# A change to a kernel

A Trainium2 kernel in Tile for eight cores. Each change is traced through the code before it is run; then its result is given, and at the end why.

## The inputs

From the reference program:

~~~python
D_MODEL = 1024
BATCH = 1
SEQ = 512
DEPTH = 1
PLE_DIM = 256
HEAD_DIM = 64
BRANCH_WIDTH = D_MODEL // 2
N_BRANCHES = 3
NSA_HEADS = BRANCH_WIDTH // HEAD_DIM
NSA_KV_GROUPS = 2
NSA_HPG = NSA_HEADS // NSA_KV_GROUPS
NSA_KV_WIDTH = NSA_KV_GROUPS * HEAD_DIM
NSA_GATE_WIDTH = 3 * NSA_HEADS
CMP_BLOCK = 32
CMP_STRIDE = 16
CMP_HIDDEN = 2 * HEAD_DIM
SEL_BLOCK = 64
SEL_TOPK = 16
WINDOW = 512
Q_BLOCK = 128
SG_GROUPS = 8
SG_CHUNK = 128
RWKV_HEADS = BRANCH_WIDTH // HEAD_DIM
DECAY_LORA = 64
AAA_LORA = 64
RK_SHIFT_WIDTH = 3 * BRANCH_WIDTH + DECAY_LORA + AAA_LORA
IN_SIZES = (BRANCH_WIDTH, 6 * NSA_KV_WIDTH, NSA_GATE_WIDTH, BRANCH_WIDTH,
            BRANCH_WIDTH, BRANCH_WIDTH, BRANCH_WIDTH,
            RK_SHIFT_WIDTH, BRANCH_WIDTH, N_BRANCHES * D_MODEL)
N_IN = 7 * BRANCH_WIDTH + 6 * NSA_KV_WIDTH + NSA_GATE_WIDTH + RK_SHIFT_WIDTH + N_BRANCHES * D_MODEL
NORM_EPS = 1e-6
LN_EPS = 1e-5
GN_EPS = 64e-5
MASK_NEG = -1e30
FORCE_BONUS = 1e4
~~~

The reference program's inputs, by name, type and shape, before any split over the cores:

~~~text
x: bfloat16 [1, 512, 1024]
p: bfloat16 [1, 1, 512, 256]
norm_g: bfloat16 [1, 1024]
w_in: bfloat16 [1, 1024, 9112]
cmp_w1: bfloat16 [1, 2, 32, 64, 128]
cmp_w2: bfloat16 [1, 2, 128, 64]
cmp_pe: bfloat16 [1, 2, 32, 64]
sg_ln_g: bfloat16 [1, 512]
sg_ln_b: bfloat16 [1, 512]
sg_w: bfloat16 [1, 8, 128, 128]
sg_b: bfloat16 [1, 8, 128]
rk_mu: bfloat16 [1, 1664]
rk_w0: bfloat16 [1, 512]
rk_w2: bfloat16 [1, 64, 512]
rk_a0: bfloat16 [1, 512]
rk_a2: bfloat16 [1, 64, 512]
rk_kk: bfloat16 [1, 8, 64]
rk_ka: bfloat16 [1, 8, 64]
rk_rk: bfloat16 [1, 8, 64]
rk_lnx_g: bfloat16 [1, 512]
rk_lnx_b: bfloat16 [1, 512]
w_branch: bfloat16 [1, 3, 512, 1024]
w_o: bfloat16 [1, 1024, 1024]
ple_norm_g: bfloat16 [1, 1024]
w_ple_gate: bfloat16 [1, 1024, 1024]
w_ple_proj: bfloat16 [1, 256, 1024]
final_norm_g: bfloat16 [1024]
~~~

## The kernel

This version passes the check below. Parts that the changes do not touch are left out, as marked.

~~~python
import concourse.bass as bass
from concourse import mybir
AF = mybir.ActivationFunctionType
ALU = mybir.AluOpType
AX = mybir.AxisListType
BF = mybir.dt.bfloat16
F32 = mybir.dt.float32
I8 = mybir.dt.int8
U8 = mybir.dt.uint8
GROUP = [list(range(8))]
E_OFF = 38.8
HALF_RATE = 0.5 * 0.6065306597126334
def input_shard_spec():
    ax = ("core_a", "core_b", "hbm")
    return {
        "sg_w": (None, ax, None, None),
        "sg_b": (None, ax, None),
        "rk_kk": (None, ax, None),
        "rk_ka": (None, ax, None),
        "rk_rk": (None, ax, None),
        "rk_w0": (None, ax),
        "rk_a0": (None, ax),
        "rk_w2": (None, None, ax),
        "rk_a2": (None, None, ax),
        "sg_ln_g": (None, ax),
        "sg_ln_b": (None, ax),
        "rk_lnx_g": (None, ax),
        "rk_lnx_b": (None, ax),
        "p": (None, None, ax, None),
    }
def kernel(tc, ins, outs):
    nc = tc.nc
    V, S, T, G = nc.vector, nc.scalar, nc.tensor, nc.gpsimd
    out = outs[0]
    W = ins["w_in"][0].rearrange("(a p) c -> p a c", p=128)
    with tc.sbuf_pool(name="sb", bufs=1) as sb, tc.sbuf_pool(name="rot", bufs=2) as rot, tc.psum_pool(name="ps", bufs=8) as pp:
        share = dict(x_sb="q1", wB2="q1", hT="q2", allf="q2", w1="q3", wG0="q3", wT="q4", wG1="q4", thw="f1", pgs="f1")
        for a, b in (("t0", "mA"), ("t1", "ksq"), ("t2", "Gm"), ("x1g", "Kk"), ("sq1", "tha"), ("Xp", "thl"), ("tg", "BKT"),
                     ("ug", "rkk"), ("X2t", "mV"), ("sq2", "mK"), ("X2g", "mR"), ("N10", "L20"), ("N11", "L21"), ("N20", "L40"), ("N21", "L41")):
            share[a] = share[b] = "s_" + a
        def sbt(name, shape, dt=BF):
            if name in share:
                return sb.tile(shape, dt, name=name, tag=share[name])
            return sb.tile(shape, dt, name=name)
        cnt = [0]
        def ps(shape, dt=F32):
            cnt[0] += 1
            return pp.tile(shape, dt, name=f"ps{cnt[0]}", tag="ps")
        x_sb = sbt("x_sb", [128, 4, 1024])
        xv = ins["x"][0].rearrange("(a p) c -> p a c", p=128)
        vinA = sbt("vinA", [8, 128])
        for i in range(4):
            nc.sync.dma_start(x_sb[:, i, :], xv[:, i, :])
            if i == 0:
                nc.scalar.dma_start(vinA[:], ins["norm_g"][0].rearrange("(a p) -> a p", p=128))
        ident = sbt("ident", [128, 128])
        G.memset(ident[:], 1.0)
        G.affine_select(ident[:], ident[:], [[1, 128]], ALU.is_equal, 0.0, base=0, channel_multiplier=-1)
        identf = sbt("identf", [128, 128], F32)
        G.tensor_copy(identf[:], ident[:])
        nhalf = sbt("nhalf", [128, 8], F32)
        G.memset(nhalf[:], -0.5)
        gpid = nc.gpsimd.partition_id()
        warm = sbt("warm", [1, 2], F32)
        S.activation(warm[:], nhalf[0:1, 0:2], AF.Exp)
        NB = 9
        vinB = sbt("vinB", [NB, 128])
        mu = ins["rk_mu"][0]
        def dup(src):
            return src.unsqueeze(0).broadcast_to([2, 64]).unsqueeze(0)
        def row(r):
            return vinB[r:r + 1, :].rearrange("a (d c) -> a d c", d=2)
        nc.scalar.dma_start(vinB[0:1, :], mu[1536:1664].unsqueeze(0))
        nc.scalar.dma_start(row(4), dup(ins["rk_w0"][0]))
        nc.scalar.dma_start(row(5), dup(ins["rk_a0"][0]))
        for i, o in ((1, 512), (2, 0), (3, 1024)):
            G.dma_start(row(i), dup(mu[bass.ds(o + gpid * 64, 64)]))
        lw2 = sbt("lw2", [128, 2, 64])
        def wload(dst, off, idx=None):
            nc.sync.dma_start(dst, W[:, :, bass.ds(off + (pid if idx is None else idx) * 64, 64)])
        wA = sbt("wA", [128, 8, 128])
        nc.sync.dma_start(wA[:], W[:, :, 4888:5016])
        pid = nc.sync.partition_id()
        grp = pid // 4
# ... lines 85 to 96 left out
        wT = sbt("wT", [128, 8, 452])
# ... lines 98 to 113 left out
        sgw = sbt("sgw", [128, 128])
        nc.sync.dma_start(sgw[:], ins["sg_w"][0, 0])
        sgb_in = sbt("sgb_in", [1, 128])
        nc.sync.dma_start(sgb_in[:], ins["sg_b"][0])
        pe_in = sbt("pe_in", [32, 2, 64])
        nc.sync.dma_start(pe_in[:], ins["cmp_pe"][0].rearrange("v l d -> l v d"))
        w2c = sbt("w2c", [128, 2, 64])
        nc.sync.dma_start(w2c[:], ins["cmp_w2"][0].rearrange("v h d -> h v d"))
        rows = sbt("rows", [128, 4, 64])
        for i, n in enumerate(("sg_ln_g", "sg_ln_b", "rk_lnx_g", "rk_lnx_b")):
            nc.sync.dma_start(rows[:, i, :], ins[n][0].partition_broadcast(128))
        w1 = sbt("w1", [128, 32, 128])
        for v in range(2):
            nc.sync.dma_start(w1[v * 64:(v + 1) * 64], ins["cmp_w1"][0, v].rearrange("l d h -> d l h"))
        wM = sbt("wM", [128, 8, 384])
        nc.sync.dma_start(wM[:], W[:, :, bass.ds(5528 + pid * 384, 384)])
        p_in = sbt("p_in", [64, 256])
        nc.sync.dma_start(p_in[:], ins["p"][0, 0])
        xo_in = sbt("xo_in", [64, 1024])
        nc.sync.dma_start(xo_in[:], ins["x"][0, bass.ds(pid * 64, 64), :])
        wPP = sbt("wPP", [128, 2, 1024])
        nc.sync.dma_start(wPP[:], ins["w_ple_proj"][0].rearrange("(a p) c -> p a c", p=128))
        wB = [sbt(f"wB{n}", [128, 4, 1024]) for n in range(3)]
        wO = sbt("wO", [128, 8, 1024])
        def pieces(dst, src, n):
            v = src.rearrange("(r p) c -> p r c", p=128)
            return [nc.sync.dma_start(dst[:, r:r + 1, :], v[:, r:r + 1, :]) for r in range(n)]
        def wbload(n):
            return pieces(wB[n], ins["w_branch"][0, n], 4)
        wbload(1)
        wbload(2)
        late_loads = pieces(wO, ins["w_o"][0], 8) + wbload(0)
        wG = [sbt(f"wG{h}", [128, 4, 1024]) for h in range(2)]
        for h in range(2):
            late_loads += pieces(wG[h], ins["w_ple_gate"][0, h * 512:(h + 1) * 512], 4)
        def behind(dma, inst):
            info = mybir.DependencyInfo(mybir.DependencyClass.Sync, mybir.DependencyReason.DATA)
            tc.add_manual_dep(dma.ins, inst.ins.name, info, reason="bulk load behind the statistics exchange")
        vinC = sbt("vinC", [16, 128])
        nc.sync.dma_start(vinC[0:8, :], ins["ple_norm_g"][0].rearrange("(a p) -> a p", p=128))
        nc.sync.dma_start(vinC[8:16, :], ins["final_norm_g"].rearrange("(a p) -> a p", p=128))
        cst = sbt("cst", [128, 4], F32)
        V.memset(cst[:, 0:1], E_OFF)
        V.memset(cst[:, 1:2], -E_OFF)
        ones = sbt("ones", [128, 128])
        V.memset(ones[:], 1.0)
        onesf = sbt("onesf", [128, 128], F32)
        V.memset(onesf[:], 1.0)
        e2 = sbt("e2", [128, 4, 130])
        V.memset(e2[:, :, 0:2], float(2.718281828459045 ** E_OFF))
        zeros = sbt("zeros", [128, 512])
        V.memset(zeros[:], 0.0)
        twoI = sbt("twoI", [128, 128])
        masks = sbt("masks", [128, 2, 128], I8)
# ... lines 168 to 173 left out
        def pool_consts():
# ... lines 175 to 190 left out
            G.affine_select(cmp_ok[:], cmp_ok[:], [[128, 4], [-16, 32]], ALU.is_ge, 0.0, base=-31, channel_multiplier=1)
        ms = tc.manual_schedule(engines={mybir.EngineType.PE, mybir.EngineType.Activation, mybir.EngineType.DVE, mybir.EngineType.Pool})
        ms.__enter__()
        normg = sbt("normg", [128, 8], F32)
        png = ps([128, 8], BF)
        T.transpose(png[:], vinA[:], ident[0:8, 0:8])
        V.tensor_copy(normg[:], png[:])
        ssum = sbt("ssum", [128, 4], F32)
        rstd = sbt("rstd", [128, 4], F32)
        diag = sbt("diag", [128, 4, 128])
        hT = sbt("hT", [128, 8, 512])
        ssb = sbt("ssb", [128, 4], F32)
        def warm_pe(n, width=512):
            pw = ps([128, 512])
            for _ in range(n):
                T.matmul(pw[:, 0:width], zeros[:, 0:128], zeros[:, 0:width], start=True, stop=True)
        warm_pe(12)
        for g in range(2):
            for i in (2 * g, 2 * g + 1):
                junk = rot.tile([128, 1024], BF, name=f"junk{i}", tag="junk")
# ... lines 211 to 248 left out
        def proj(pj, w, parts, lo=0, hi=8):
            m = min(w.shape[2], 128)
            for a in range(lo, hi):
                for o in range(0, parts, m):
                    T.matmul(pj[o:o + m, :], w[:, a, :], hT[:, a, :], start=a == 0, stop=a == 7, skip_group_check=True)
        def mix_a(name, col, pj, parts):
            tmp = rot.tile([128, 520], BF, name=name + "_t", tag="mixt")
            V.memset(tmp[0:parts, 7:8], 0.0)
            S.activation(tmp[0:parts, 8:520], pj[0:parts, :], AF.Copy, scale=vec[0:parts, col:col + 1])
            return tmp
        def mix_b(name, col, pj, tmp, parts):
            res = sbt(name, [128, 512])
            V.scalar_tensor_tensor(res[0:parts, :], pj[0:parts, :], omu[0:parts, col:col + 1], tmp[0:parts, 7:519], ALU.mult, ALU.add)
            return res
        def mm(dst, lhs, rhs):
            T.matmul(dst, lhs, rhs, start=True, stop=True)
        def rowb(i):
            return rows[:, i, :].unsqueeze(1).broadcast_to([128, 4, 64])
        tht = sbt("tht", [128, 4, 195], F32)
        sil = sbt("sil", [128, 4, 192])
# ... lines 269 to 277 left out
        def send(n):
            with tc.collective(replica_groups=GROUP, shared_outs=[yr[n][:]], sems=1) as cc:
                (recv,) = cc.sems
                inc = cc.remote_dma_broadcast_einops(yr[n][0:64, 1:9, :], ysend[n][0:64], remote_sem=recv, rearrange="R p S f -> S p R f")
                inc += cc.remote_dma_broadcast_einops(yr[n][64:128, 0:8, :], ysend[n][64:128], remote_sem=recv, rearrange="R p S f -> S p R f")
                cc.wait_inc(recv, inc, acquire=[yr[n][:]])
        def turn(n, y):
            p = ps([128, 4, 128], BF)
            for i in range(4):
                for h in range(2):
                    T.transpose(p[h * 64:(h + 1) * 64, i, :], y[:, i, :], ident[:])
            o = ysend[n][:].rearrange("p (a s) f -> p a (s f)", s=2)
            S.copy(o[:, 0:2], p[:, 0:2])
            V.tensor_copy(o[:, 2:4], p[:, 2:4])
        def bft(name):
            return sbt(name, [128, 8, 64])
        tl = {}
        mgv = mgr[:].rearrange("p r (m f) -> p (r m) f", m=3)
        def tail_x():
            pxo = ps([128, 8, 64], BF)
            for j in range(8):
                T.transpose(pxo[:, j, :], xo_in[:, j * 128:(j + 1) * 128], ident[0:64, 0:64])
            tl["xoT"] = bft("xoT")
            S.copy(tl["xoT"][:], pxo[:])
            ppt = ps([128, 4, 64], BF)
            for k in range(2):
                T.transpose(ppt[:, k, :], p_in[:, k * 128:(k + 1) * 128], ident[0:64, 0:64])
            T.transpose(ppt[:, 2, 0:16], vinC[:], ident[0:16, 0:16])
            tl["pT"] = sbt("pT", [128, 2, 64])
            V.tensor_copy(tl["pT"][:], ppt[:, 0:2, :])
            tl["vecC"] = sbt("vecC", [128, 16], F32)
            V.tensor_copy(tl["vecC"][:], ppt[:, 2, 0:16])
        def tail_ple():
            ppp = ps([128, 8, 64])
            for j in range(8):
                for k in range(2):
                    T.matmul(ppp[:, j, :], wPP[:, k, j * 128:(j + 1) * 128], tl["pT"][:, k, :], start=k == 0, stop=k == 1)
            tl["ple"] = bft("ple")
            S.copy(tl["ple"][:], ppp[:])
        def pX_init():
            tl["pX"] = [ps([128, 4, 64]) for h in range(2)]
            for h in range(2):
                T.matmul(tl["pX"][h][:], twoI[:], tl["xoT"][:, 4 * h:4 * h + 4, :], start=True, stop=False, skip_group_check=True)
        def zmm(n, h):
            if h == 0:
                tl["z", n] = ps([128, 8, 64])
            for j in range(4 * h, 4 * h + 4):
                for r in range(4):
                    T.matmul(tl["z", n][:, j, :], wB[n][:, r, j * 128:(j + 1) * 128], yr[n][:, 2 * r + 1, :], start=r == 0, stop=r == 3)
        def zgate(n, h):
            if h == 0:
                tl["t", n] = bft(f"t{n}")
            q = slice(4 * h, 4 * h + 4)
            V.scalar_tensor_tensor(tl["t", n][:, q], mgv[:, 8 * n + 4 * h:8 * n + 4 * h + 4, :], 1.0, tl["z", n][:, q], ALU.add, ALU.mult)
        def omm(n, h, last=False):
            for j in range(8):
                for k in range(4 * h, 4 * h + 4):
                    T.matmul(tl["pX"][j // 4][:, j % 4, :], wO[:, k, j * 128:(j + 1) * 128], tl["t", n][:, k, :], start=False, stop=last and k == 7, skip_group_check=True)
        def background():
            stats = sbt("stats", [128, 4, 6], F32)
            mv_st = sbt("mv_st", [128, 4, 2], F32)
            st_all = sbt("st_all", [128, 8, 8], F32)
            def tok_evac(i, pt):
                V.bn_stats(stats[:, i, :], pt[:, 64:128])
                S.activation(tht[:, i, :], pt[:, 256:451], AF.Tanh, scale=0.5)
                V.bn_aggr(mv_st[:, i, :], stats[:, i, :])
                S.copy(tv[:, i, :], pt[:, 0:128])
                V.scalar_tensor_tensor(sil[:, i, :], tht[:, i, 0:192], 1.0, pt[:, 256:448], ALU.add, ALU.mult)
                return S.copy(vx[:, i, :, 0:64], pt[:, 128:256].rearrange("p (b f) -> p b f", b=2))
            prev = None
            for i in range(4):
                pt = ps([128, 452])
                for h in range(4):
                    for a in range(2 * h, 2 * h + 2):
                        T.matmul(pt[:, 0:451], hT[:, a, i * 128:(i + 1) * 128], wT[:, a, 0:451], start=a == 0, stop=a == 7)
                    if h == 1 and prev is not None:
                        tok_evac(i - 1, prev)
                    yield
                prev = pt
            ppe = ps([128, 32], BF)
            for v in range(2):
                T.transpose(ppe[v * 64:(v + 1) * 64, :], pe_in[:, v, :], ident[0:32, 0:32])
            pc = ps([128, 512])
            proj(pc, wC, 128, 0, 2)
# ... lines 362 to 366 left out
            with tc.collective(replica_groups=GROUP, shared_outs=[st_all[:]], sems=1) as cc:
                (recv,) = cc.sems
                inc = cc.remote_dma_broadcast_einops(st_all[:], mv_st[:].rearrange("p a b -> p (a b)"), remote_sem=recv, repeat="R p f -> S p R f")
                cc.wait_inc(recv, inc, acquire=[st_all[:]])
            V.tensor_scalar(hsil[:], sil[:, :, 128:192], 0.5, None, ALU.mult)
            peT = sbt("peT", [128, 2, 16])
# ... lines 373 to 453 left out
            def score(b, i):
                lo, hi = b * 64, (b + 1) * 64
                n = (i + 1) * 128
                sc = sc_t[b, i] = ps([128, 512])
                T.matmul(sc[:, 0:n], qT[lo:hi, i * 128:(i + 1) * 128], kT[lo:hi, 0:n], start=True, stop=False, skip_group_check=True)
                T.matmul(sc[:, n - 128:n], ident[:], mask_neg[:], start=False, stop=True, skip_group_check=True)
                V.reduce_max(mx[:, b, i:i + 1], sc[:, 0:n], axis=AX.X)
                V.tensor_scalar(nmx[:, b, i:i + 1], mx[:, b, i:i + 1], -0.125, None, ALU.mult)
            def expo(b, i):
                n = (i + 1) * 128
                pr = pr_t[b, i] = rot.tile([128, 512], BF, name=f"pr{b}{i}", tag="pr")
                S.activation(pr[:, 0:n], sc_t[b, i][:, 0:n], AF.Exp, bias=nmx[:, b, i:i + 1], scale=0.125)
            def trans(b, i):
                ptr = ps([128, 4, 128], BF)
                for k in range(i + 1):
                    T.transpose(ptr[:, k, :], pr_t[b, i][:, k * 128:(k + 1) * 128], ident[:])
                prT = prT_t[b, i] = rot.tile([128, 4, 128], BF, name=f"prT{b}{i}", tag="prT")
                if (b + i) % 2 == 0:
                    S.copy(prT[:, 0:i + 1, :], ptr[:, 0:i + 1, :])
                else:
                    V.tensor_copy(prT[:, 0:i + 1, :], ptr[:, 0:i + 1, :])
            def av(b, i):
                if pos[b] is None:
                    pos[b] = ps([128, 4, 66])
                for k in range(i + 1):
                    T.matmul(pos[b][:, i, 0:65], prT_t[b, i][:, k, :], vx[:, k, b, 0:65], start=k == 0, stop=k == i)
            mg = sbt("mg", [128, 8, 3, 64])
            pms = {}
            def mg_mm(m, h):
                if h == 0:
                    pms[m] = ps([128, 512])
                for a in range(4 * h, 4 * h + 4):
                    T.matmul(pms[m][:], wM[:, a, m * 128:(m + 1) * 128], hT[:, a, :], start=a == 0, stop=a == 7)
            def mg_ev(m):
                S.activation(mg[:, :, m, :], pms[m][:].rearrange("p (s f) -> p s f", s=8), AF.Tanh, scale=0.5)
            hids = []
            def cmp_a():
                for v in range(2):
                    hth = sbt(f"hth{v}", [128, 31], F32)
                    S.activation(hth[:], phs[v][:, 0:31], AF.Tanh, scale=0.5)
                    hh = sbt(f"hh{v}", [128, 31], F32)
                    V.scalar_tensor_tensor(hh[:], hth[:], 1.0, phs[v][:, 0:31], ALU.add, ALU.mult)
                    hid = sbt(f"hid{v}", [128, 31])
                    V.tensor_scalar(hid[:], hh[:], 0.5, None, ALU.mult)
                    hids.append(hid)
            kv = {}
            def cmp_b():
                pkc = ps([64, 32])
                mm(pkc[:, 0:31], w2c[:, 0, :], hids[0][:])
                kcmp = kv["k"] = sbt("kcmp", [64, 31])
                V.tensor_copy(kcmp[:], pkc[:, 0:31])
                pvc = ps([31, 64])
                mm(pvc[:], hids[1][:], w2c[:, 1, :])
                vcmp = kv["v"] = sbt("vcmp", [31, 64])
                S.copy(vcmp[:], pvc[:])
# ... lines 509 to 520 left out
            def cmp_d():
                V.reduce_sum(rsum[:, 0, :], kv["p"][:], axis=AX.X)
                pcb = kv["pb"] = sbt("pcb", [128, 4, 31])
                V.tensor_tensor(pcb[:], kv["p"][:], cmp_ok[:, :, 0:31], ALU.mult)
            def cmp_e():
                pct = ps([31, 4, 128], BF)
                for i in range(4):
                    T.transpose(pct[:, i, :], kv["pb"][:, i, :], ident[:])
                pcT = kv["pT"] = sbt("pcT", [31, 4, 128])
                V.tensor_copy(pcT[:], pct[:])
            def cmp_f():
                poc = kv["o"] = ps([128, 4, 64])
                for i in range(4):
                    mm(poc[:, i, :], kv["pT"][:, i, :], kv["v"][:])
            def sg_out():
                pmx = kv["mx"] = ps([128, 4, 64])
                mm(pmx[:], sgwT[:], vn[:])
            def sg_out2():
                V.scalar_tensor_tensor(y1[:], kv["mx"][:], sgb[:], usg[:], ALU.add, ALU.mult)
# ... lines 540 to 543 left out
            def rb(b):
                return rinv[:, b, :].unsqueeze(2).broadcast_to([128, 4, 64])
            def gate_b(b):
                V.reciprocal(rinv[:, b, :], rsum[:, b, :])
                V.tensor_tensor(rinv[:, b, :], rinv[:, b, :], gates[:, :, b], ALU.mult)
            def cmp_g():
                gate_b(0)
                V.tensor_tensor(oc[:], kv["o"][:], rb(0), ALU.mult)
            def sel_out():
                V.tensor_copy(rsum[:, 1, :], pos[0][:, :, 64])
                gate_b(1)
                V.tensor_tensor(o0[:, 0], pos[0][:, :, 0:64], rb(1), ALU.mult)
                V.tensor_tensor(oc[:], oc[:], o0[:, 0], ALU.add)
            V.tensor_scalar(gates[:], tht[:, :, 192:195], 0.25, 0.25, ALU.mult, ALU.add)
            order = [(b, 3 - i) for b in range(2) for i in range(4)]
            def send_mg():
                mg_ev(2)
                with tc.collective(replica_groups=GROUP, shared_outs=[mgr[:]], sems=1) as cc:
                    (recv,) = cc.sems
                    inc = cc.remote_dma_broadcast_einops(mgr[:], mg[:].rearrange("p s m f -> p s (m f)"), remote_sem=recv, rearrange="R p S f -> S p R f")
                    cc.wait_inc(recv, inc, acquire=[mgr[:]])
            def MG(m, h):
                return lambda: mg_mm(m, h)
# ... lines 567 to 577 left out
                for f in extra[t][:1]:
                    f()
                if 0 <= t - 3 < 8:
                    av(*order[t - 3])
                for f in extra[t][1:]:
                    f()
                yield
            V.tensor_copy(rsum[:, 2, :], pos[1][:, :, 64])
            gate_b(2)
            V.tensor_tensor(o0[:, 1], pos[1][:, :, 0:64], rb(2), ALU.mult)
            V.tensor_tensor(o0[:, 1], oc[:], o0[:, 1], ALU.add)
            V.tensor_tensor(y0[:], o0[:, 1], sil[:, :, 0:64], ALU.mult)
            for h in range(2):
                zgate(1, h)
            omm(1, 0)
            omm(1, 1)
            turn(0, y0)
            send(0)
            for h in range(2):
                zgate(2, h)
            omm(2, 0)
            omm(2, 1)
            yield
        bgen = background()
        def bg(n=1):
            for _ in range(n):
                next(bgen, None)
        pj = ps([128, 512])
        proj(pj, wA, 128)
        tmp = mix_a("mA", 0, pj, 128)
        mA = mix_b("mA", 0, pj, tmp, 128)
        pj = ps([128, 512])
        proj(pj, wK, 128)
        thl = sbt("thl", [64, 512])
        S.activation(thl[:], mA[0:64, :], AF.Tanh)
        tmp = mix_a("mK", 1, pj, 128)
        mK = mix_b("mK", 1, pj, tmp, 128)
        pW = ps([128, 512])
        mm(pW[:], lw2[0:64].rearrange("p d c -> p (d c)"), thl[:])
        pA = ps([128, 512])
        mm(pA[:], lw2[64:128].rearrange("p d c -> p (d c)"), mA[64:128, :])
        thw = sbt("thw", [128, 512], F32)
        S.activation(thw[:], pW[:], AF.Tanh, bias=hb[:, 0:1], scale=0.5)
        tha = sbt("tha", [128, 512])
        S.activation(tha[:], pA[:], AF.Tanh, bias=hb[:, 1:2], scale=0.5)
        pjV = ps([128, 512])
        proj(pjV, wV, 64)
        ksq = sbt("ksq", [64, 512])
        S.activation(ksq[:], mK[0:64, :], AF.Square, scale=vec[0:64, 6:7])
        pn = ps([128, 4])
        for c in range(4):
            mm(pn[:, c:c + 1], ksq[:, c * 128:(c + 1) * 128], ones[0:64, 0:1])
        cs = sbt("cs", [128, 4, 128], F32)
        e3 = sbt("e3", [128, 4, 128])
        eT = sbt("eT", [64, 4], F32)
        def scan(c):
            V.tensor_tensor_scan(cs[:, c, :], onesf[:], thw[:, c * 128:(c + 1) * 128], 0.0, ALU.add, ALU.add)
        def exps(g):
            q = slice(2 * g, 2 * g + 2)
            S.activation(e3[:, q], cs[:, q], AF.Exp, bias=cst[:, 1:2], scale=HALF_RATE)
            S.activation(e2[:, q, 2:130], cs[:, q], AF.Exp, bias=cst[:, 0:1], scale=-HALF_RATE)
        Kk = sbt("Kk", [128, 512])
        V.tensor_scalar(Kk[:], mK[:], vec[:, 6:7], None, ALU.mult)
        scan(0)
        scan(1)
# ... lines 643 to 655 left out
        Gm = sbt("Gm", [128, 512])
        V.tensor_scalar(Gm[:], tha[:], gs[:, 0:1], gs[:, 1:2], ALU.mult, ALU.add)
        KN = sbt("KN", [128, 512])
# ... lines 659 to 662 left out
        BK = sbt("BK", [128, 4, 128])
        AR = sbt("AR", [128, 4, 2, 128])
# ... lines 665 to 673 left out
        def gt(name, w=128):
            return [sbt(f"{name}{g}", [128, 2, w]) for g in range(2)]
        RHS, Loff, LakT, A1T, A2T, A3T, TT = (gt(n) for n in ("RHS", "Loff", "LakT", "A1T", "A2T", "A3T", "TT"))
        L8, X0, X1, X2, WU, N4T = (gt(n) for n in ("L8", "X0", "X1", "X2", "WU", "N4T"))
# ... lines 678 to 680 left out
        BKT = sbt("BKT", [128, 4, 128])
        VT = sbt("VT", [128, 4, 64])
# ... lines 683 to 686 left out
        GR = range(2)
        def front(g):
            q = slice(2 * g, 2 * g + 2)
            pL = ps([128, 2, 2, 128])
            for c in range(2):
                mm(pL[:, 0, c, :], BK[0:64, 2 * g + c, :], AR[0:64, 2 * g + c, 0, :])
            for c in range(2):
                mm(pL[:, 1, c, :], AR[0:64, 2 * g + c, 0, :], BK[0:64, 2 * g + c, :])
            V.copy_predicated(LTd[:, q], mu8[:, 0, :].unsqueeze(1).broadcast_to([128, 2, 128]), pL[:, 0])
            V.copy_predicated(Ld[:, q], mu8[:, 1, :].unsqueeze(1).broadcast_to([128, 2, 128]), pL[:, 1])
            S.copy(Lraw[g][:], pL[:, 1])
            G.tensor_tensor(A1T[g][:], LTd[:, q], idb2, ALU.add)
            for c in range(2):
                G.affine_select(Loff[g][:, c, :], Lraw[g][:, c, :], [[-16, 8], [0, 16]], ALU.is_ge, 0.0, base=-16, channel_multiplier=1)
        def s1(g):
            p = ps([128, 2, 2, 128])
            for c in range(2):
                cc = 2 * g + c
                mm(p[:, 0, c, :], LTd[:, cc, :], Ld[:, cc, :])
                mm(p[:, 1, c, :], Ld[:, cc, :], LTd[:, cc, :])
            S.copy(L2[g][:], p[:])
        def s2(g):
            p = ps([128, 2, 2, 128])
            for c in range(2):
                mm(p[:, 0, c, :], L2[g][:, 1, c, :], L2[g][:, 0, c, :])
                mm(p[:, 1, c, :], L2[g][:, 0, c, :], L2[g][:, 1, c, :])
            S.copy(L4[g][:], p[:])
            p = ps([128, 2, 128])
            for c in range(2):
                mm(p[:, c, :], L2[g][:, 0, c, :], A1T[g][:, c, :])
            V.tensor_tensor(A2T[g][:], p[:], A1T[g][:], ALU.add)
        def s3(g):
            p = ps([128, 2, 2, 128])
            for c in range(2):
                mm(p[:, 0, c, :], L4[g][:, 1, c, :], L4[g][:, 0, c, :])
                mm(p[:, 1, c, :], L4[g][:, 0, c, :], A2T[g][:, c, :])
            S.copy(L8[g][:], p[:, 0])
            V.tensor_tensor(A3T[g][:], p[:, 1], A2T[g][:], ALU.add)
        def s4(g):
            p = ps([128, 2, 128])
            for c in range(2):
                mm(p[:, c, :], L8[g][:, c, :], A3T[g][:, c, :])
            V.tensor_tensor(TT[g][:], p[:], A3T[g][:], ALU.add)
        def s5(g):
            p = ps([128, 2, 2, 128])
            for c in range(2):
                mm(p[:, 0, c, :], TT[g][:, c, :], Loff[g][:, c, :])
                mm(p[:, 1, c, :], Loff[g][:, c, :], TT[g][:, c, :])
            N1[g] = sbt(f"N1{g}", [128, 2, 2, 128])
            S.copy(N1[g][:], p[:])
            p = ps([128, 2, 128])
            for c in range(2):
                mm(p[:, c, :], TT[g][:, c, :], RHS[g][:, c, :])
            V.tensor_copy(X0[g][:], p[:])
        def s6(g):
            p = ps([128, 2, 2, 128])
            for c in range(2):
                mm(p[:, 0, c, :], N1[g][:, 1, c, :], N1[g][:, 0, c, :])
                mm(p[:, 1, c, :], N1[g][:, 0, c, :], N1[g][:, 1, c, :])
            N2[g] = sbt(f"N2{g}", [128, 2, 2, 128])
            S.copy(N2[g][:], p[:])
            p = ps([128, 2, 128])
            for c in range(2):
                mm(p[:, c, :], N1[g][:, 1, c, :], X0[g][:, c, :])
            V.tensor_tensor(X1[g][:], p[:], X0[g][:], ALU.add)
        def s7(g):
            p = ps([128, 2, 2, 128])
            for c in range(2):
                mm(p[:, 0, c, :], N2[g][:, 0, c, :], N2[g][:, 1, c, :])
                mm(p[:, 1, c, :], N2[g][:, 1, c, :], X1[g][:, c, :])
            S.copy(N4T[g][:], p[:, 0])
            V.tensor_tensor(X2[g][:], p[:, 1], X1[g][:], ALU.add)
        def s8(g):
            p = ps([128, 2, 128])
            for c in range(2):
                mm(p[:, c, :], N4T[g][:, c, :], X2[g][:, c, :])
            V.tensor_tensor(WU[g][:], p[:], X2[g][:], ALU.add)
        rkk = sbt("rkk", [128, 512])
        yadd = sbt("yadd", [128, 4, 64])
        ymul = sbt("ymul", [128, 4, 64])
        bon = sbt("bon", [128, 4], F32)
        def bonus_0():
            V.scalar_tensor_tensor(rkk[64:128, :], Fm[64:128, :], vec[64:128, 8:9], mR[64:128, :], ALU.mult, ALU.mult)
        def bonus_a():
            pbo = ps([128, 4])
            for c in range(4):
                mm(pbo[:, c:c + 1], rkk[64:128, c * 128:(c + 1) * 128], ones[64:128, 0:1])
            V.tensor_copy(bon[:], pbo[:])
        def bonus_b():
            V.tensor_tensor(yadd[:], VT[:], bon[:].unsqueeze(2).broadcast_to([128, 4, 64]), ALU.mult)
            V.tensor_tensor(yadd[:], yadd[:], rowb(3), ALU.add)
            V.tensor_tensor(yadd[:], yadd[:], hsil[:], ALU.mult)
            V.tensor_tensor(ymul[:], hsil[:], rowb(2), ALU.mult)
        bg(2)
        for g in GR:
            front(g)
        bg(2)
        for g in GR:
            s1(g)
        mV = mix_b("mV", 3, pjV, tmpV, 64)
        pbt = ps([128, 4, 128], BF)
        for c in range(4):
            T.transpose(pbt[:, c, :], BK[:, c, :], ident[:])
        bg(2)
        for g in GR:
            s2(g)
        mR = mix_b("mR", 2, pjR, tmpR, 128)
        S.copy(BKT[:], pbt[:])
        pav = ps([128, 2, 4, 64], BF)
        for c in range(4):
            T.transpose(pav[:, 0, c, :], AR[0:64, c, 0, :], ident[0:64, 0:64])
            T.transpose(pav[:, 1, c, :], mV[0:64, c * 128:(c + 1) * 128], ident[0:64, 0:64])
        for g in GR:
            pak = ps([128, 2, 128])
            for c in range(2):
                mm(pak[:, c, :], BK[64:128, 2 * g + c, :], AR[64:128, 2 * g + c, 0, :])
            S.copy(Lakraw[g][:], pak[:])
            G.affine_select(LakT[g][:], Lakraw[g][:], [[0, 2], [1, 128]], ALU.is_gt, 0.0, base=0, channel_multiplier=-1)
        bg(2)
        for g in GR:
            s3(g)
        V.tensor_copy(VT[:], pav[:, 1])
        for g in GR:
            V.tensor_copy(RHS[g][:, :, 0:64], pav[:, 0, 2 * g:2 * g + 2, :])
        V.tensor_tensor(AR[:, :, 1, :], mR[:].rearrange("p (c t) -> p c t", c=4), e2[:, :, 2:130], ALU.mult)
        bg(2)
        for g in GR:
            s4(g)
        for g in GR:
            plv = ps([128, 2, 64])
            for c in range(2):
                mm(plv[:, c, :], LakT[g][:, c, :], VT[:, 2 * g + c, :])
            S.copy(RHS[g][:, :, 64:128], plv[:])
        bg(2)
        for g in GR:
            s5(g)
        bonus_0()
        MrbT, MrkT, Mraw = gt("MrbT"), gt("MrkT"), [sbt(f"Mraw{g}", [128, 2, 2, 128]) for g in range(2)]
        bg(2)
        for g in GR:
            s6(g)
        for g in GR:
            for h in range(2):
                prm = ps([128, 2, 128])
                for c in range(2):
                    mm(prm[:, c, :], BK[h * 64:(h + 1) * 64, 2 * g + c, :], AR[h * 64:(h + 1) * 64, 2 * g + c, 1, :])
                S.copy(Mraw[g][:, h], prm[:])
            G.affine_select(MrbT[g][:], Mraw[g][:, 0], [[0, 2], [1, 128]], ALU.is_ge, 0.0, base=0, channel_multiplier=-1)
            G.affine_select(MrkT[g][:], Mraw[g][:, 1], [[0, 2], [1, 128]], ALU.is_ge, 0.0, base=0, channel_multiplier=-1)
        for g in GR:
            s7(g)
        bonus_a()
        bg(2)
        for g in GR:
            s8(g)
        bg(2)
        pC = ps([64, 4, 64])
        T.matmul(pC[:], zeros[:, 0:64], zeros[:, 0:256], start=True, stop=False, skip_group_check=True)
        pY = ps([128, 4, 64])
        T.matmul(pY[:], zeros[:, 0:128], zeros[:, 0:256], start=True, stop=False, skip_group_check=True)
        for c in range(4):
            T.matmul(pY[:, c, :], MrkT[c // 2][:, c % 2, :], VT[:, c, :], start=False, stop=False, skip_group_check=True)
        for c in range(3):
            T.matmul(pC[:, c, :], BKT[:, c, 64:128], VT[:, c, :], start=False, stop=False, skip_group_check=True)
        GT = sbt("GT", [64, 4, 64], F32)
        RwT = [sbt(f"RwT{g}", [64, 2, 128]) for g in GR]
        idf64 = identf[0:64, 0:64].unsqueeze(1)
        for g in GR:
            n = 2 - g
            pG = ps([64, 2, 64])
            for c in range(n):
                mm(pG[:, c, :], WU[g][:, c, 0:64], BKT[:, 2 * g + c, 0:64])
            for c in range(n):
                T.matmul(pC[:, 2 * g + c, :], BKT[:, 2 * g + c, 0:64], WU[g][:, c, 64:128], start=False, stop=g == 0 and c == 0, skip_group_check=True)
            V.tensor_tensor(GT[:, 2 * g:2 * g + n, :], pG[:, 0:n, :], idf64.broadcast_to([64, n, 64]), ALU.add)
            pRw = ps([64, 2, 128])
            for c in range(2):
                mm(pRw[:, c, :], WU[g][:, c, 0:64], MrbT[g][:, c, :])
            V.tensor_tensor(RwT[g][:], pRw[:], AR[0:64, 2 * g:2 * g + 2, 1, :], ALU.add)
            for c in range(2):
                T.matmul(pY[:, 2 * g + c, :], MrbT[g][:, c, :], WU[g][:, c, 64:128], start=False, stop=g == 0 and c == 0, skip_group_check=True)
        Stf = sbt("Stf", [64, 4, 64], F32)
        Stb = sbt("Stb", [64, 4, 64])
# ... lines 870 to 875 left out
        def state(c):
            if c > 0:
                T.matmul(pC[:, c, :], GT[:, c, :], Stf[:, c, :], start=False, stop=True, skip_group_check=True)
            V.tensor_scalar(Stf[:, c + 1, :], pC[:, c, :], eT[:, c:c + 1], None, ALU.mult)
            S.activation(Stb[:, c + 1, :], pC[:, c, :], AF.Copy, scale=eT[:, c:c + 1])
        def out_mm(c):
            T.matmul(pY[:, c, :], RwT[c // 2][:, c % 2, :], Stb[:, c, :], start=False, stop=True, skip_group_check=True)
        def norm_a(c):
            V.bn_stats(yst[:, c, :], pY[:, c, :])
            V.bn_aggr(ymv[:, c, :], yst[:, c, :])
            V.tensor_scalar(yve[:, c:c + 1], ymv[:, c, 1:2], 64e-5, None, ALU.add)
            G.tensor_tensor(yrs[:, c:c + 1], yve[:, c:c + 1], nhalf[:, 0:1], ALU.pow)
        def norm_p(c):
            V.scalar_tensor_tensor(yn[:, c, :], pY[:, c, :], ymv[:, c, 0:1], ymul[:, c, :], ALU.subtract, ALU.mult)
        def norm_b(c):
            V.scalar_tensor_tensor(y2[:, c, :], yn[:, c, :], yrs[:, c:c + 1], yadd[:, c, :], ALU.mult, ALU.add)
        def norm_c(c):
            py2 = ps([128, 128], BF)
            for h in range(2):
                T.transpose(py2[h * 64:(h + 1) * 64, :], y2[:, c, :], ident[:])
            V.tensor_copy(ysend[2][:, 2 * c:2 * c + 2, :].rearrange("p s f -> p (s f)"), py2[:])
        norm_a(0)
        state(0)
        bonus_b()
        bg(1)
        state(1)
        out_mm(1)
        norm_p(0)
        norm_a(1)
        bg(1)
        state(2)
        out_mm(2)
        norm_b(0)
        norm_p(1)
        norm_a(2)
        bg(1)
        out_mm(3)
        norm_a(3)
        norm_b(1)
        norm_p(2)
        norm_p(3)
        norm_b(2)
        norm_c(0)
        norm_c(1)
        norm_c(2)
        bg(1)
        norm_b(3)
        norm_c(3)
        send(2)
        bg(60)
        HJ = [slice(4 * h, 4 * h + 4) for h in range(2)]
        def vb(lo):
            return tl["vecC"][:, lo:lo + 4].unsqueeze(2).broadcast_to([128, 4, 64])
        ple, pX = tl["ple"], tl["pX"]
        for h in range(2):
            zmm(0, h)
            zgate(0, h)
        omm(0, 0)
        omm(0, 1, last=True)
        x1g, sq1, Xp = bft("x1g"), bft("sq1"), bft("Xp")
        for h in range(2):
            V.tensor_tensor(x1g[:, HJ[h]], pX[h][:], vb(4 * h), ALU.mult)
            S.activation(sq1[:, HJ[h]], pX[h][:], AF.Square)
        pg = [ps([128, 4, 64]) for h in range(2)]
        for h in range(2):
            T.matmul(pg[h][:], zeros[:, 0:128], zeros[:, 0:256], start=True, stop=False, skip_group_check=True)
        ps1 = ps([64, 2])
        def gmm(h):
            for j in range(8):
                for k in range(4 * h, 4 * h + 4):
                    T.matmul(pg[j // 4][:, j % 4, :], wG[k // 4][:, k % 4, j * 128:(j + 1) * 128], x1g[:, k, :], start=False, stop=k == 7, skip_group_check=True)
        gmm(0)
        for j in range(8):
            T.matmul(ps1[:, 0:1], sq1[:, j, :], ones[:, 0:1], start=j == 0, stop=j == 7)
        v1 = sbt("v1", [64, 1], F32)
        V.tensor_scalar(v1[:], ps1[:, 0:1], 4.0 / 1024, 16e-6, ALU.mult, ALU.add)
        r1 = sbt("r1", [64, 1], F32)
        G.tensor_tensor(r1[:], v1[:], nhalf[0:64, 0:1], ALU.pow)
        for h in range(2):
            V.tensor_tensor(Xp[:, HJ[h]], pX[h][:], ple[:, HJ[h]], ALU.add)
        gmm(1)
        pr1 = ps([128, 64])
        T.matmul(pr1[:], r1[:].broadcast_to([64, 128]), identf[0:64, 0:64], start=True, stop=True)
        r1b = sbt("r1b", [128, 64], F32)
        V.tensor_copy(r1b[:], pr1[:])
        pgs = sbt("pgs", [128, 8, 64], F32)
        tg, ug, X2, sq2, X2g = bft("tg"), bft("ug"), bft("X2t"), bft("sq2"), bft("X2g")
        for h in range(2):
            V.tensor_tensor(pgs[:, HJ[h]], pg[h][:], r1b[:].unsqueeze(1).broadcast_to([128, 4, 64]), ALU.mult)
            S.activation(tg[:, HJ[h]], pgs[:, HJ[h]], AF.Tanh)
        for h in range(2):
            V.tensor_tensor(ug[:, HJ[h]], tg[:, HJ[h]], ple[:, HJ[h]], ALU.mult)
            V.tensor_tensor(X2[:, HJ[h]], Xp[:, HJ[h]], ug[:, HJ[h]], ALU.add)
            S.activation(sq2[:, HJ[h]], X2[:, HJ[h]], AF.Square)
        for h in range(2):
            V.tensor_tensor(X2g[:, HJ[h]], X2[:, HJ[h]], vb(8 + 4 * h), ALU.mult)
        pf = ps([128, 512], BF)
        ps2 = ps([128, 2])
        def turn_out(h):
            for j in range(4 * h, 4 * h + 4):
                T.transpose(pf[h * 64:(h + 1) * 64, (j % 4) * 128:(j % 4 + 1) * 128], X2g[:, j, :], ident[:])
        turn_out(0)
        for j in range(8):
            for h in range(2):
                T.matmul(ps2[h * 64:(h + 1) * 64, 0:1], sq2[:, j, :], ones[:, 0:1], start=j == 0, stop=j == 7, skip_group_check=True)
        turn_out(1)
        v2 = sbt("v2", [128, 1], F32)
        V.tensor_scalar(v2[:], ps2[:, 0:1], 1.0 / 1024, 4e-6, ALU.mult, ALU.add)
        r2 = sbt("r2", [128, 1], F32)
        G.tensor_tensor(r2[:], v2[:], nhalf[:, 0:1], ALU.pow)
        fin = sbt("fin", [128, 512])
        V.tensor_scalar(fin[:, 0:256], pf[:, 0:256], r2[:], None, ALU.mult)
        S.activation(fin[:, 256:512], pf[:, 256:512], AF.Copy, scale=r2[:])
        allf = sbt("allf", [128, 8, 512])
        with tc.collective(replica_groups=GROUP, shared_outs=[allf[:]], sems=1) as cc:
            (recv,) = cc.sems
            inc = cc.remote_dma_broadcast_einops(allf[:], fin[:], remote_sem=recv, repeat="R p f -> S p R f")
            cc.wait_inc(recv, inc, acquire=[allf[:]])
        ov = out[0].rearrange("(r t) (h c) -> h t r c", t=64, h=2)
        for h in range(2):
            nc.sync.dma_start(ov[h], allf[h * 64:(h + 1) * 64])
        ms.__exit__(None, None, None)
~~~

## The check

Each version is built for the chip and then run in the instruction-level simulator with its race detector on. The run must end, and the outputs must be finite and agree with the reference within bounds. A version can fail by a data race, a semaphore race, a deadlock, NaN or inf, wrong values, a read of memory that it has not written, or a refusal by the build. The simulator fills memory that was never written with NaN and refuses most reads of bytes that still belong to an earlier tile. Tile gives a tile its slot at its first write; tiles of one tag take their slots in the order in which the code first writes them, while other ready work may be reordered; a deadlock over slots is found when the kernel is built. The race detector takes semaphore waits and drains, with what follows from them, as order. Queue order serves between TensorE's matmuls and transposes, except in the row-tile case below; on another engine it does not order a compute instruction's write after an earlier compute instruction's read, whatever the distance. It also counts as data races, when nothing orders them, two engines on one PSUM bank and 32-partition quadrant, reads included; two matmuls from different row tiles of one tiling mode into one bank and quadrant; and two Pool instructions in which different Q7 cores both read or both write the same 16 partitions, the cores being counted from each operand's start partition. A wait on an engine's compute instruction covers its earlier compute instructions. Most reads of SBUF or PSUM bytes last written under another tensor's name are refused, padding included.

## Change 1, to the kernel above

~~~diff
--- before.py
+++ after.py
@@ -1,5 +1,6 @@
 import concourse.bass as bass
 from concourse import mybir
+from concourse.replica_groups import get_cc_xor_peer_info
 AF = mybir.ActivationFunctionType
 ALU = mybir.AluOpType
 AX = mybir.AxisListType
@@ -34,8 +35,8 @@
     out = outs[0]
     W = ins["w_in"][0].rearrange("(a p) c -> p a c", p=128)
     with tc.sbuf_pool(name="sb", bufs=1) as sb, tc.sbuf_pool(name="rot", bufs=2) as rot, tc.psum_pool(name="ps", bufs=8) as pp:
-        share = dict(x_sb="q1", wB2="q1", hT="q2", allf="q2", w1="q3", wG0="q3", wT="q4", wG1="q4", thw="f1", pgs="f1")
-        for a, b in (("t0", "mA"), ("t1", "ksq"), ("t2", "Gm"), ("x1g", "Kk"), ("sq1", "tha"), ("Xp", "thl"), ("tg", "BKT"),
+        share = dict(x_sb="q1", wB2="q1", hT="q2", allf="q2", w1="q3", wG0="q3", wT="q4", wG1="q4", thw="f1")
+        for a, b in (("t0", "mA"), ("t1", "ksq"), ("t2", "Gm"), ("x1g", "Kk"), ("sq1", "tha"), ("tg", "BKT"),
                      ("ug", "rkk"), ("X2t", "mV"), ("sq2", "mK"), ("X2g", "mR"), ("N10", "L20"), ("N11", "L21"), ("N20", "L40"), ("N21", "L41")):
             share[a] = share[b] = "s_" + a
         def sbt(name, shape, dt=BF):
@@ -149,9 +150,11 @@
         def behind(dma, inst):
             info = mybir.DependencyInfo(mybir.DependencyClass.Sync, mybir.DependencyReason.DATA)
             tc.add_manual_dep(dma.ins, inst.ins.name, info, reason="bulk load behind the statistics exchange")
-        vinC = sbt("vinC", [16, 128])
-        nc.sync.dma_start(vinC[0:8, :], ins["ple_norm_g"][0].rearrange("(a p) -> a p", p=128))
-        nc.sync.dma_start(vinC[8:16, :], ins["final_norm_g"].rearrange("(a p) -> a p", p=128))
+        vinC = sbt("vinC", [8, 128])
+        g3 = sbt("g3", [128, 512])
+        nc.sync.dma_start(vinC[:], ins["ple_norm_g"][0].rearrange("(a p) -> a p", p=128))
+        for h in range(2):
+            nc.sync.dma_start(g3[h * 64:(h + 1) * 64, :], ins["final_norm_g"][h * 512:(h + 1) * 512].partition_broadcast(64))
         cst = sbt("cst", [128, 4], F32)
         V.memset(cst[:, 0:1], E_OFF)
         V.memset(cst[:, 1:2], -E_OFF)
@@ -302,17 +305,20 @@
             ppt = ps([128, 4, 64], BF)
             for k in range(2):
                 T.transpose(ppt[:, k, :], p_in[:, k * 128:(k + 1) * 128], ident[0:64, 0:64])
-            T.transpose(ppt[:, 2, 0:16], vinC[:], ident[0:16, 0:16])
+            T.transpose(ppt[:, 2, 0:8], vinC[:], ident[0:8, 0:8])
             tl["pT"] = sbt("pT", [128, 2, 64])
             V.tensor_copy(tl["pT"][:], ppt[:, 0:2, :])
-            tl["vecC"] = sbt("vecC", [128, 16], F32)
-            V.tensor_copy(tl["vecC"][:], ppt[:, 2, 0:16])
+            tl["vecC"] = sbt("vecC", [128, 8], F32)
+            V.tensor_copy(tl["vecC"][:], ppt[:, 2, 0:8])
+            ps2 = tl["pairsum"] = sbt("pairsum", [128, 2, 64], F32)
+            for h in range(2):
+                G.tensor_tensor(ps2[:, h, :], identf[:, 0:64], identf[:, 64:128], ALU.add)
         def tail_ple():
-            ppp = ps([128, 8, 64])
-            for j in range(8):
-                for k in range(2):
-                    T.matmul(ppp[:, j, :], wPP[:, k, j * 128:(j + 1) * 128], tl["pT"][:, k, :], start=k == 0, stop=k == 1)
-            tl["ple"] = bft("ple")
+            ppp = ps([128, 512])
+            for k in range(2):
+                for h in range(2):
+                    T.matmul(ppp[h * 64:(h + 1) * 64, :], tl["pT"][:, k, :], wPP[:, k, h * 512:(h + 1) * 512], start=k == 0, stop=k == 1, skip_group_check=True)
+            tl["ple"] = sbt("ple", [128, 512])
             S.copy(tl["ple"][:], ppp[:])
         def pX_init():
             tl["pX"] = [ps([128, 4, 64]) for h in range(2)]
@@ -587,16 +593,15 @@
             V.tensor_tensor(o0[:, 1], pos[1][:, :, 0:64], rb(2), ALU.mult)
             V.tensor_tensor(o0[:, 1], oc[:], o0[:, 1], ALU.add)
             V.tensor_tensor(y0[:], o0[:, 1], sil[:, :, 0:64], ALU.mult)
-            for h in range(2):
-                zgate(1, h)
-            omm(1, 0)
-            omm(1, 1)
             turn(0, y0)
             send(0)
+            for n in (1, 2):
+                for h in range(2):
+                    zgate(n, h)
             for h in range(2):
-                zgate(2, h)
-            omm(2, 0)
-            omm(2, 1)
+                q = slice(4 * h, 4 * h + 4)
+                V.tensor_tensor(tl["t", 1][:, q], tl["t", 1][:, q], tl["t", 2][:, q], ALU.add)
+                omm(1, h)
             yield
         bgen = background()
         def bg(n=1):
@@ -777,17 +782,17 @@
             V.tensor_tensor(yadd[:], yadd[:], rowb(3), ALU.add)
             V.tensor_tensor(yadd[:], yadd[:], hsil[:], ALU.mult)
             V.tensor_tensor(ymul[:], hsil[:], rowb(2), ALU.mult)
-        bg(2)
+        bg(3)
         for g in GR:
             front(g)
-        bg(2)
+        bg(3)
         for g in GR:
             s1(g)
         mV = mix_b("mV", 3, pjV, tmpV, 64)
         pbt = ps([128, 4, 128], BF)
         for c in range(4):
             T.transpose(pbt[:, c, :], BK[:, c, :], ident[:])
-        bg(2)
+        bg(3)
         for g in GR:
             s2(g)
         mR = mix_b("mR", 2, pjR, tmpR, 128)
@@ -802,14 +807,14 @@
                 mm(pak[:, c, :], BK[64:128, 2 * g + c, :], AR[64:128, 2 * g + c, 0, :])
             S.copy(Lakraw[g][:], pak[:])
             G.affine_select(LakT[g][:], Lakraw[g][:], [[0, 2], [1, 128]], ALU.is_gt, 0.0, base=0, channel_multiplier=-1)
-        bg(2)
+        bg(3)
         for g in GR:
             s3(g)
         V.tensor_copy(VT[:], pav[:, 1])
         for g in GR:
             V.tensor_copy(RHS[g][:, :, 0:64], pav[:, 0, 2 * g:2 * g + 2, :])
         V.tensor_tensor(AR[:, :, 1, :], mR[:].rearrange("p (c t) -> p c t", c=4), e2[:, :, 2:130], ALU.mult)
-        bg(2)
+        bg(3)
         for g in GR:
             s4(g)
         for g in GR:
@@ -817,12 +822,12 @@
             for c in range(2):
                 mm(plv[:, c, :], LakT[g][:, c, :], VT[:, 2 * g + c, :])
             S.copy(RHS[g][:, :, 64:128], plv[:])
-        bg(2)
+        bg(3)
         for g in GR:
             s5(g)
         bonus_0()
         MrbT, MrkT, Mraw = gt("MrbT"), gt("MrkT"), [sbt(f"Mraw{g}", [128, 2, 2, 128]) for g in range(2)]
-        bg(2)
+        bg(3)
         for g in GR:
             s6(g)
         for g in GR:
@@ -836,10 +841,10 @@
         for g in GR:
             s7(g)
         bonus_a()
-        bg(2)
+        bg(3)
         for g in GR:
             s8(g)
-        bg(2)
+        bg(3)
         pC = ps([64, 4, 64])
         T.matmul(pC[:], zeros[:, 0:64], zeros[:, 0:256], start=True, stop=False, skip_group_check=True)
         pY = ps([128, 4, 64])
@@ -897,18 +902,18 @@
         norm_a(0)
         state(0)
         bonus_b()
-        bg(1)
+        bg(2)
         state(1)
         out_mm(1)
         norm_p(0)
         norm_a(1)
-        bg(1)
+        bg(2)
         state(2)
         out_mm(2)
         norm_b(0)
         norm_p(1)
         norm_a(2)
-        bg(1)
+        bg(2)
         out_mm(3)
         norm_a(3)
         norm_b(1)
@@ -918,7 +923,7 @@
         norm_c(0)
         norm_c(1)
         norm_c(2)
-        bg(1)
+        bg(2)
         norm_b(3)
         norm_c(3)
         send(2)
@@ -932,66 +937,62 @@
             zgate(0, h)
         omm(0, 0)
         omm(0, 1, last=True)
-        x1g, sq1, Xp = bft("x1g"), bft("sq1"), bft("Xp")
+        x1g, sq1, x1b = bft("x1g"), bft("sq1"), bft("x1b")
         for h in range(2):
             V.tensor_tensor(x1g[:, HJ[h]], pX[h][:], vb(4 * h), ALU.mult)
             S.activation(sq1[:, HJ[h]], pX[h][:], AF.Square)
-        pg = [ps([128, 4, 64]) for h in range(2)]
-        for h in range(2):
-            T.matmul(pg[h][:], zeros[:, 0:128], zeros[:, 0:256], start=True, stop=False, skip_group_check=True)
-        ps1 = ps([64, 2])
-        def gmm(h):
-            for j in range(8):
-                for k in range(4 * h, 4 * h + 4):
-                    T.matmul(pg[j // 4][:, j % 4, :], wG[k // 4][:, k % 4, j * 128:(j + 1) * 128], x1g[:, k, :], start=False, stop=k == 7, skip_group_check=True)
-        gmm(0)
-        for j in range(8):
-            T.matmul(ps1[:, 0:1], sq1[:, j, :], ones[:, 0:1], start=j == 0, stop=j == 7)
-        v1 = sbt("v1", [64, 1], F32)
-        V.tensor_scalar(v1[:], ps1[:, 0:1], 4.0 / 1024, 16e-6, ALU.mult, ALU.add)
-        r1 = sbt("r1", [64, 1], F32)
-        G.tensor_tensor(r1[:], v1[:], nhalf[0:64, 0:1], ALU.pow)
-        for h in range(2):
-            V.tensor_tensor(Xp[:, HJ[h]], pX[h][:], ple[:, HJ[h]], ALU.add)
-        gmm(1)
-        pr1 = ps([128, 64])
-        T.matmul(pr1[:], r1[:].broadcast_to([64, 128]), identf[0:64, 0:64], start=True, stop=True)
-        r1b = sbt("r1b", [128, 64], F32)
-        V.tensor_copy(r1b[:], pr1[:])
-        pgs = sbt("pgs", [128, 8, 64], F32)
-        tg, ug, X2, sq2, X2g = bft("tg"), bft("ug"), bft("X2t"), bft("sq2"), bft("X2g")
-        for h in range(2):
-            V.tensor_tensor(pgs[:, HJ[h]], pg[h][:], r1b[:].unsqueeze(1).broadcast_to([128, 4, 64]), ALU.mult)
-            S.activation(tg[:, HJ[h]], pgs[:, HJ[h]], AF.Tanh)
-        for h in range(2):
-            V.tensor_tensor(ug[:, HJ[h]], tg[:, HJ[h]], ple[:, HJ[h]], ALU.mult)
-            V.tensor_tensor(X2[:, HJ[h]], Xp[:, HJ[h]], ug[:, HJ[h]], ALU.add)
-            S.activation(sq2[:, HJ[h]], X2[:, HJ[h]], AF.Square)
-        for h in range(2):
-            V.tensor_tensor(X2g[:, HJ[h]], X2[:, HJ[h]], vb(8 + 4 * h), ALU.mult)
-        pf = ps([128, 512], BF)
-        ps2 = ps([128, 2])
-        def turn_out(h):
-            for j in range(4 * h, 4 * h + 4):
-                T.transpose(pf[h * 64:(h + 1) * 64, (j % 4) * 128:(j % 4 + 1) * 128], X2g[:, j, :], ident[:])
-        turn_out(0)
+        pg = ps([128, 512])
+        ps1 = ps([128, 2])
+        def gmm(k):
+            for h in range(2):
+                T.matmul(pg[h * 64:(h + 1) * 64, :], x1g[:, k, :], wG[k // 4][:, k % 4, h * 512:(h + 1) * 512], start=k == 0, stop=k == 7, skip_group_check=True)
+        for k in range(4):
+            gmm(k)
         for j in range(8):
             for h in range(2):
-                T.matmul(ps2[h * 64:(h + 1) * 64, 0:1], sq2[:, j, :], ones[:, 0:1], start=j == 0, stop=j == 7, skip_group_check=True)
-        turn_out(1)
+                T.matmul(ps1[h * 64:(h + 1) * 64, 0:1], sq1[:, j, :], ones[:, 0:1], start=j == 0, stop=j == 7, skip_group_check=True)
+        v1 = sbt("v1", [128, 1], F32)
+        V.tensor_scalar(v1[:], ps1[:, 0:1], 4.0 / 1024, 16e-6, ALU.mult, ALU.add)
+        r1 = sbt("r1", [128, 1], F32)
+        G.tensor_tensor(r1[:], v1[:], nhalf[:, 0:1], ALU.pow)
+        S.copy(x1b[:, HJ[0]], pX[0][:])
+        V.tensor_copy(x1b[:, HJ[1]], pX[1][:])
+        for k in range(4, 8):
+            gmm(k)
+        pxT = ps([128, 512], BF)
+        for j in range(8):
+            h = j // 4
+            T.transpose(pxT[h * 64:(h + 1) * 64, (j % 4) * 128:(j % 4 + 1) * 128], x1b[:, j, :], ident[:])
+        tg, ug, X2, Xp, X2g, fin = (sbt(n, [128, 512]) for n in ("tg", "ug", "X2t", "Xp", "X2g", "fin"))
+        ssx = sbt("ssx", [128, 2], F32)
+        HC = [slice(256 * h, 256 * h + 256) for h in range(2)]
+        for h in range(2):
+            S.activation(tg[:, HC[h]], pg[:, HC[h]], AF.Tanh, scale=r1[:])
+            V.tensor_tensor(Xp[:, HC[h]], pxT[:, HC[h]], ple[:, HC[h]], ALU.add)
+        for h in range(2):
+            V.tensor_tensor(ug[:, HC[h]], tg[:, HC[h]], ple[:, HC[h]], ALU.mult)
+            V.tensor_tensor(X2[:, HC[h]], Xp[:, HC[h]], ug[:, HC[h]], ALU.add)
+            S.activation(sq1[:].rearrange("p a b -> p (a b)")[:, HC[h]], X2[:, HC[h]], AF.Square, accum_out=ssx[:, h:h + 1])
+        ps2 = ps([128, 2])
+        for h in range(2):
+            T.matmul(ps2[:, 0:1], tl["pairsum"][:].rearrange("p a b -> p (a b)"), ssx[:, h:h + 1], start=h == 0, stop=h == 1)
         v2 = sbt("v2", [128, 1], F32)
+        V.tensor_tensor(X2g[:], X2[:], g3[:], ALU.mult)
         V.tensor_scalar(v2[:], ps2[:, 0:1], 1.0 / 1024, 4e-6, ALU.mult, ALU.add)
         r2 = sbt("r2", [128, 1], F32)
         G.tensor_tensor(r2[:], v2[:], nhalf[:, 0:1], ALU.pow)
-        fin = sbt("fin", [128, 512])
-        V.tensor_scalar(fin[:, 0:256], pf[:, 0:256], r2[:], None, ALU.mult)
-        S.activation(fin[:, 256:512], pf[:, 256:512], AF.Copy, scale=r2[:])
+        V.tensor_scalar(fin[:], X2g[:], r2[:], None, ALU.mult)
+        ms.__exit__(None, None, None)
         allf = sbt("allf", [128, 8, 512])
         with tc.collective(replica_groups=GROUP, shared_outs=[allf[:]], sems=1) as cc:
             (recv,) = cc.sems
-            inc = cc.remote_dma_broadcast_einops(allf[:], fin[:], remote_sem=recv, repeat="R p f -> S p R f")
-            cc.wait_inc(recv, inc, acquire=[allf[:]])
+            for arm in tc.SwitchCoreId([mybir.EngineType.Pool], n=128):
+                rank = arm.logical % 8
+                to = get_cc_xor_peer_info(arm.logical, rank, node_id_4=arm.node_id_4)
+                cc.remote_dma(allf[:, rank, :], fin[:], remote_sem=recv, pid=to.peer_pid, routing_id=to.peer_routing_id, dma_engine_mask=to.peer_dma_mask)
+                if rank == 0:
+                    total = sum(get_cc_xor_peer_info(arm.logical + r, r, node_id_4=arm.node_id_4).peer_dma_mask.bit_count() for r in range(8))
+                    cc.wait_inc(recv, total, acquire=[allf[:]])
         ov = out[0].rearrange("(r t) (h c) -> h t r c", t=64, h=2)
         for h in range(2):
             nc.sync.dma_start(ov[h], allf[h * 64:(h + 1) * 64])
-        ms.__exit__(None, None, None)
~~~

### Trace

1. Hunks in order.
 - Import of `get_cc_xor_peer_info`.
 - `share`: `pgs` leaves tag `f1`, and `Xp`/`thl` no longer share a tag.
 - `vinC` becomes [8,128]; new `g3` [128,512] bf16 with two broadcast loads.
 - `tail_x`: 8-column transpose, `vecC` [128,8], new `pairsum` [128,2,64] fp32 on Pool.
 - `tail_ple`: token-major, one bank `ppp` [128,512].
 - End of `background`: `turn(0)`/`send(0)` first, both gates, `t1 += t2`, one `omm(1, h)` per half.
 - `bg(2)` becomes `bg(3)` nine times; `bg(1)` becomes `bg(2)` four times.
 - Tail rewritten token-major: `pg`, `ps1`, `x1b`, `pxT`, `ssx`, `ps2`, `fin`.
 - `ms.__exit__` moves ahead of the last collective; the broadcast becomes `remote_dma` under `SwitchCoreId`.

2. Tags. Without its entry `thl` takes its own tag, and so does `Xp`; `thw` is alone on `f1`. `mK` stays under `s_sq2` with no second user. `X2t` [128,512] goes over `mV` [128,512], `tg` over `BKT` (512 elements), `X2g` over `mR`, `ug` over `rkk`, `sq1` over `tha`: sizes agree at 1 KiB each. The first users end in the recurrence, before the tail's first writes. Growth is about 3.5 KiB (`g3`, `x1b`, `Xp` 1 KiB each, `pairsum` 512 B); lines are left out, so no total can be formed.

3. `g3` and the layout. `g3[h*64:(h+1)*64, :]` gets `final_norm_g[h*512:(h+1)*512]` on 64 partitions. `X2g` multiplies `X2[:]` by `g3[:]`, and `X2` row h*64+t holds columns h*512 onward of token t. Output view `(r t) (h c) -> h t r c` agrees with `allf[h*64:(h+1)*64]`. Both loads cover every byte of `g3` before the read.

4. `tail_ple`. Stationary `pT[:, k, :]` is [128,64], moving is 512 columns, and the output is 64 partitions at 0 or 64. Does `start` for h=1 clear h=0's bits? The Trainium skill's PSUM page gives the zero region as bank × quadrants written; h=0 covers quadrants 0–1 and h=1 covers 2–3. So k=0 starts both halves and k=1 adds to both. `ppp` is 512 × 4 = 2048 B, exactly one bank.

5. `pairsum`. `identf[:, 0:64] + identf[:, 64:128]` gives 1 where p mod 64 = m, in both h slots, so all 128 columns are written. As stationary operand, `ps2[m]` sums `ssx` rows m mod 64 and 64 + m mod 64. h=0 starts, h=1 adds the second column. That is the full 1024-column square sum in every row. Pool reads and writes only SBUF here.

6. Tail gate. `gmm(k)`: k=0 starts each half, k=3 is a middle trip, k=7 stops; `wG[k//4][:, k%4, h*512:]` contracts the same rows as the removed code. `ps1` puts token sums on rows t and 64+t, so `r1` [128,1] fits `scale=r1[:]` for `pg`. The removed multiply by `r1b` and this scale give the same tanh argument. `x1b` is written in halves by ScalarE and VectorE from two different `pX` tiles. `pxT` is written by transposes j=0..7: j=0 at rows 0–63, columns 0–127; j=7 at rows 64–127, columns 384–511. All of `pxT` is covered before `Xp` reads it. `sq1` is rewritten by Square after the `ps1` matmuls read it, and Tile sees both accesses under one tile. `ssx` is written per column by `accum_out`.

7. Merged branches. Is `pX` still the same sum? `omm` is linear in `t`, so wO·(t1+t2) replaces two sums. `omm(1, 0)` reads k=0..3, which the h=0 add has just written; `omm(1, 1)` reads 4..7. `omm(0, 1, last=True)` still closes the group. The added bf16 rounding is small.

8. `bg` counts. The printed calls before `send(2)` go from 9·2+4=22 to 27+8=35. Could `background` reach `zmm(2, …)`, which reads `yr[2]`, before `send(2)` writes it? Printed yields are 16 in the token loop and one per attention trip; the lists `extra` and any yields between are left out. The same gap hides how many PSUM tiles would be live beside `pC` and `pY`. This stays open, as a risk without a verdict.

9. The last collective. Each core runs the arm of its own id: `rank = arm.logical % 8`, `to = get_cc_xor_peer_info(arm.logical, rank, ...)`. By the name, the peer is logical xor rank. Core 0: 0^0=0. Core 3: 3^3=0. Core 7: 7^7=0. The wait's sum agrees: it takes senders `arm.logical + r` with mask r, all arriving at rank 0. Each sends `fin` into `allf[:, rank, :]`, so core 0 receives slots 0..7 and waits for the total.

10. Who writes `allf` on cores 1 to 7? The removed line, `remote_dma_broadcast_einops(allf[:], fin[:], ..., repeat="R p f -> S p R f")`, filled it on every core. The new arms aim only at rank 0, and no local copy into `allf` exists. With `if rank == 0:` the wait and its `acquire` also disappear from those seven cores.

11. Is the read limited to rank 0? `nc.sync.dma_start(ov[h], allf[h * 64:(h + 1) * 64])` stands outside the arms and the `with`, so cores 1–7 issue it as well. On them the slot of tag `q2` was last written as `hT` ([128,8,512], the same 8 KiB). All eight r slots therefore still hold another tile's bytes, under another name, which the check refuses. It happens on every schedule. If `shared_outs` alone counted as a write, or those cores' outputs were not looked at, the read could go unnoticed; no printed line shows either.

12. Semaphore on core 0. One wait for the sum of all eight increments on `recv`, with no intermediate value used; core 0's own transfer is part of it. Whether `bit_count()` of the mask is the increment per transfer cannot be settled from the printed lines, and the Trainium skill does not say for this call.

13. Weighing. The arithmetic of the token-major tail holds. The `bg` pacing is only a possible fault. The certain one on the printed lines is that cores 1–7 store `allf` without anything having written it there, over the old `hT` bytes. The forecast is a refused stale read at the final output DMA, with doubt about how the other cores' outputs are treated.

Verdict before the run: it reads memory that it has not written, or goes out of bounds (chance of passing: 35 in 100).

### Result

The version read memory that it had not written, or went out of bounds.

~~~text
concourse.bass_interp.WorkerFailure: Worker process crashed during simulation: 2 (exit code 1), 3 (exit code 1), 5 (exit code 1), 8 (exit code 1)
Worker 2 raised RuntimeError: Attempt to read data for sbuf tensor allf_1701 (id: 242) accessed memory that's potentially conflicting with
- hT_253 (line 44, id: 56)
(The other workers' errors are in this exception's `raised`, and on stderr.)
~~~

## Trying a fix

Steps 10 and 11 found this fault. Worker 2's message names the read of `allf_1701` (id 242) over `hT_253` (id 56), the two tenants of tag `q2`. Every core stores `allf`, so the repair has to deliver all eight slots and the wait to every core.

~~~diff
--- before.py
+++ after.py
@@ -987,11 +987,6 @@
         with tc.collective(replica_groups=GROUP, shared_outs=[allf[:]], sems=1) as cc:
             (recv,) = cc.sems
-            for arm in tc.SwitchCoreId([mybir.EngineType.Pool], n=128):
-                rank = arm.logical % 8
-                to = get_cc_xor_peer_info(arm.logical, rank, node_id_4=arm.node_id_4)
-                cc.remote_dma(allf[:, rank, :], fin[:], remote_sem=recv, pid=to.peer_pid, routing_id=to.peer_routing_id, dma_engine_mask=to.peer_dma_mask)
-                if rank == 0:
-                    total = sum(get_cc_xor_peer_info(arm.logical + r, r, node_id_4=arm.node_id_4).peer_dma_mask.bit_count() for r in range(8))
-                    cc.wait_inc(recv, total, acquire=[allf[:]])
+            inc = cc.remote_dma_broadcast_einops(allf[:], fin[:], remote_sem=recv, repeat="R p f -> S p R f")
+            cc.wait_inc(recv, inc, acquire=[allf[:]])
         ov = out[0].rearrange("(r t) (h c) -> h t r c", t=64, h=2)
         for h in range(2):
~~~

Each core receives all eight `fin` slices, and both output DMAs wait for the announced count, so no `hT` bytes are read. The token-major tail and merged branches stay. No tile or space is added. The remaining risk is a race, or a wrong value from the new tail or the `bg` pacing, that the refusal hid; the traced arithmetic makes a pass more likely than not. Chance of passing: 79 in 100.

The patched version passed the check.

The pass bears out the cure: all eight slots arrive on every core before the store. "has to deliver all eight slots and the wait" is too strong: the join already gave those cores the wait, and storing only on the receiving core could also do, untried. The patch gives up the one-core gather and leaves its import unused. Whether the other cores' outputs are compared stays open; the patched version was not run on a chip.

## Why change 1 failed

The deciding rule comes from the check's description: most reads of SBUF or PSUM bytes last written under another tensor's name are refused. Before change 1 the broadcast wrote every core's `allf` and the store waited for it, so the shared slot was safe there.

On a chip, memory carries no names: the failing version would store leftover `hT` bytes on the seven cores and only the checker objects (not run). Core 0 receives all eight slots either way.

The trace in hindsight. The forecast was right. Steps 10 and 11 decided it.

Step 10 is false in one remark: "the wait and its `acquire` also disappear from those seven cores". `wait_inc` here only declares a count for the acquired `allf`; the store reads `allf` after the join, so it waits for the largest total over the arms, and the join pads the arms that announced less. The missing write alone is the fault.

The result settles that `shared_outs` does not count as a local write for the check that refused this read. Step 11's other doubt is false: the refusal comes at the read itself, so it does not matter to it whether those cores' outputs are compared. Step 8 rested on left-out lines; its recount, 22 to 35, holds, and the patched version keeps that pacing. Its list of printed yields leaves one out, the `yield` at the end of `background`. Step 9's peer came from the function's name, and worker 2's error fits it.

To carry over. When a broadcast to all cores becomes sends to one core, check every later read of the receive buffer on the cores that no longer receive, especially where its slot earlier held another tile.
